# A change to a kernel

A Trainium2 kernel in raw Bass. Each change is traced through the code before it is run; then its result is given, and at the end why.

## The inputs

From the reference program:

~~~python
D_MODEL = 1024
BATCH = 1
SEQ = 256
DEPTH = 2
N_A = DEPTH // 2
N_B = DEPTH - N_A
GLA_HEADS = 4
GLA_QK = D_MODEL // 2
GLA_V = D_MODEL
GLA_HEAD_K = GLA_QK // GLA_HEADS
GLA_HEAD_V = GLA_V // GLA_HEADS
GATE_RANK = 16
GATE_TAU = 16.0
GLA_CHUNK = 64
GLA_IN = 2 * GLA_QK + 2 * GLA_V + GATE_RANK
SB_HEADS = 16
SB_HEAD_DIM = D_MODEL // SB_HEADS
BLOCK_Q = 128
D_FF = 4 * D_MODEL
DEEPNORM_ALPHA = (2.0 * DEPTH) ** 0.25
DEEPNORM_BETA = (8.0 * DEPTH) ** -0.25
LN_EPS = 1e-5
RMS_EPS = 1e-6
HEAD_DIM = 64
N_FOX_HEADS = D_MODEL // (2 * HEAD_DIM)
N_RET_HEADS = D_MODEL // (2 * HEAD_DIM)
FOX_WIDTH = N_FOX_HEADS * HEAD_DIM
RET_WIDTH = N_RET_HEADS * HEAD_DIM
MIX_WIDTH = FOX_WIDTH + RET_WIDTH
D_FF_2 = -(-8 * D_MODEL // (3 * 128)) * 128
CONV_WIDTH = 3
PLE_DIM = 256
Q_BLOCK = 128
RET_CHUNK = 128
ROPE_BASE = 10000.0
NORM_EPS = 1e-6
GN_EPS = 1e-5
IN_SIZES = (FOX_WIDTH, FOX_WIDTH, FOX_WIDTH, N_FOX_HEADS, RET_WIDTH, RET_WIDTH, RET_WIDTH, RET_WIDTH)
def setup_inputs(seed=0):
    out = dict(first_inputs(seed))
    for name, value in second_inputs(seed + 1).items():
        if name != "x":
            out[name + "_2"] = value
    return out
def setup_inputs(seed=0):
    import zlib
    import numpy as np
    out = dict(_drawn_inputs(seed))
    spreads = {}
    factors = {'gla_b_a': 4.48,
     'gla_norm_g': 8.0,
     'forget_bias_2': 25.52,
     'conv_b_2': 8.0,
     'ple_norm_w_2': 5.037}
    for name, (base, spread) in spreads.items():
        noise = np.random.default_rng([zlib.crc32(name.encode()), seed]).standard_normal(out[name].shape)
        drawn = base * np.exp(spread * noise) if base else spread * noise
        out[name] = __import__('jax').numpy.asarray(drawn.astype(out[name].dtype))
    for name, factor in factors.items():
        out[name] = (out[name] * factor).astype(out[name].dtype)
    return out
~~~

## The kernel

This version passes the check below. Parts that the changes do not touch are left out, as marked.

~~~python
import concourse.bass as bass
from concourse import mybir
from contextlib import ExitStack
import numpy as np
S = 256
D = 1024
NT = D // 128
FF = 4096
FF2 = 2816
DEPTH = 2
CW = 2048
N_UP = FF // 256
N_FF = FF2 // 256
FT = FF2 // 128
ALPHA = (2.0 * DEPTH) ** 0.25
LN_EPS, RMS_EPS = 1e-5, 1e-6
GN_EPS = LN_EPS
GLA_H, SB_H, FOX_H, RET_H = 4, 16, 8, 8
GLA_SCALE = 128 ** -0.5
C_GLA_IN = 0
C_GLA_O = C_GLA_IN + 12
C_MLP = [C_GLA_O + 4, 0]
C_SB_IN = C_MLP[0] + 2 * N_UP
C_SB_O = C_SB_IN + 12
# ... lines 25 to 27 left out
C_IN = [C_B2 + PER_B2 * n for n in range(DEPTH)]
C_OUT = [c + 14 for c in C_IN]
C_FFN = [c + 18 for c in C_IN]
C_PROJ = [c + 3 * N_FF for c in C_FFN]
C_GATE = [c + 1 for c in C_PROJ]
N_CHUNKS = C_B2 + PER_B2 * DEPTH
RAW, SPLIT = 6, 3
AHEAD = 2
FREE = dict(gla_in=0, mlp0=12, sb_in=12 + N_UP, mlp1=24 + N_UP, in0=24 + 2 * N_UP, in1=38 + 2 * N_UP)
ZERO = dict(mlp0=0, mlp1=1, ffn0=2, ffn1=3)
H_OF = {1: 0, 2: 4, 3: 8, 5: 12, 7: 16, 11: 18}
PV = dict(ln_g=0, ln_b=32, b_a=64, gla_g=68, attn_w=70, ffn_w=86, ple_w=102, fin_w=118, conv_w=126,
          conv_b=126 + 6 * FT)
NPV = 126 + 8 * FT
CONST = dict(ident=0, ones=128, blk=384, tri=512, neg=640, perm=768, scan=896, mask=1152, cos=1536, sin=1792, eps=2048)
NCONST = 2050
def build_program(nc, xT, wstream, wa1, wa2, wf, fbias, pT, params, consts, decay, out):
    f32, f32r = mybir.dt.float32, mybir.dt.float32r
    ALU, ACT = mybir.AluOpType, mybir.ActivationFunctionType
    ctx = ExitStack()
    with ctx:
        def sb(name, shape, dt=f32):
            return ctx.enter_context(nc.sbuf_tensor(name, shape, dt))
        def sem(name):
            return ctx.enter_context(nc.semaphore(name))
# ... lines 53 to 59 left out
        sq = sb("sq", [128, NT, S])
        qT = sb("qT", [128, NT, S])
        kT = sb("kT", [128, NT, S])
        v = sb("v", [128, 2, D])
        gT = sb("gT", [128, NT, S])
        hhi = sb("hhi", [128, 3, 2, S], f32r)
        hlo = sb("hlo", [128, 3, 2, S], f32r)
        misc = sb("misc", [128, 3072])
        cst = sb("cst", [128, NCONST])
        pv = sb("pv", [128, NPV])
        wa1_sb = sb("wa1_sb", [128, NT, 16])
        wa2_sb = sb("wa2_sb", [16, 512])
        wf_sb = sb("wf_sb", [128, DEPTH, NT, FOX_H])
        fb_sb = sb("fb_sb", [FOX_H, DEPTH])
        low_rank = sb("low_rank", [16, 3, S])
        a1_sb, cum = low_rank[:, 0, :], low_rank[0:FOX_H, :, :]
        r_col = sb("r_col", [128, 2])
        stat = sb("stat", [128, 4, 8])
        def const(name, n):
            return cst[:, CONST[name]:CONST[name] + n]
        def par(name, i):
            return pv[:, PV[name] + i:PV[name] + i + 1]
        ident, blk, tri, neg, perm = (const(n, 128) for n in ("ident", "blk", "tri", "neg", "perm"))
        ones = const("ones", 128)
        cosT, sinT, scanm, maskadd = const("cos", S), const("sin", S), const("scan", S), const("mask", 384)
        eps_col = {LN_EPS: const("eps", 1), RMS_EPS: const("eps", 2)[:, 1:2]}
        def flat(t):
            return t[:, :, :].rearrange("p t s -> p (t s)")
        yf, sqf, qf, kf, gf = (flat(t) for t in (y, sq, qT, kT, gT))
        rs = misc[:, 2048:3072]
        rs1 = misc[:, 2048:2304]
        dec = misc[:, 0:2048].rearrange("p (h s) -> p h s", h=RET_H)
        def wide(ap, n):
            return ap.unsqueeze(1).to_broadcast([ap.shape[0], n, ap.shape[1]])
        def pair(t, j):
            return t[:, 2 * j:2 * j + 2, :]
        def two(ap):
            return ap.rearrange("p (t s) -> p t s", t=2)
        acc = ctx.enter_context(nc.psum_tensor("acc", [128, NT, S], f32))
        ring = ctx.enter_context(nc.psum_tensor("ring", [128, 4, 512], f32))
        def bank(i):
            return ring[:, i, :]
        def acc_bank(i):
            return acc[:, 2 * i:2 * i + 2, :].rearrange("p t s -> p (t s)")
        def in_bank(j):
            return j if j < 4 else j % 2
        raw_in = [sem(f"raw_in{i}") for i in range(RAW)]
        hi_made, lo_made = sem("hi_made"), sem("lo_made")
        chunk_used = sem("chunk_used")
        gemm_free = sem("gemm_free")
        const_in, x_in, par_in, dec_in, p_in = (sem(n) for n in ("const_in", "x_in", "par_in", "dec_in", "p_in"))
        out_made, out_in = sem("out_made"), sem("out_in")
        acc_zero, acc_done, out_done = sem("acc_zero"), sem("acc_done"), sem("out_done")
        xh_made, x_made, h_made = sem("xh_made"), sem("x_made"), sem("h_made")
        y_made, mean_done, yc_made = sem("y_made"), sem("mean_done"), sem("yc_made")
        sq_made, var_done, rs_made = (sem(n) for n in ("sq_made", "var_done", "rs_made"))
        hid_cross, hid_sq, hid_hi, hid_lo = (sem(n) for n in ("hid_cross", "hid_sq", "hid_hi", "hid_lo"))
        a_cross, a_sum, g_cross, g_sum = (sem(n) for n in ("a_cross", "a_sum", "g_cross", "g_sum"))
        a_copied, conv_step, conv_made, gelu_made = (sem(n) for n in ("a_copied", "conv_step", "conv_made", "gelu_made"))
        prod_made, prod_hi, prod_lo = sem("prod_made"), sem("prod_hi"), sem("prod_lo")
        p_hi, p_lo, sig_made = sem("p_hi"), sem("p_lo"), sem("sig_made")
        wf_made, r_col_done, r_col_copied = sem("wf_made"), sem("r_col_done"), sem("r_col_copied")
        silu_made, sq_summed = sem("silu_made"), sem("sq_summed")
        z_scaled, gelu_scaled = sem("z_scaled"), sem("gelu_scaled")
        dve_own, act_own, pool_own = sem("dve_own"), sem("act_own"), sem("pool_own")
        (a1_done, a1_copied, gate_done, g_ln, g_cum, g_exp, g_kend, g_dec, g_attd, g_attc, g_attm, g_ktd, g_ktc,
         g_ud, g_st, g_od, g_sq, g_var, g_rs) = (sem("gla_" + n) for n in (
             "a1_done", "a1_copied", "gate_done", "ln", "cum", "exp", "kend", "dec", "attd", "attc", "attm",
             "ktd", "ktc", "ud", "st", "od", "sq", "var", "rs"))
        s_z, s_ln, s_sp, s_L, s_lw, s_w, s_wm, s_o = (sem("sb_" + n) for n in ("z", "ln", "sp", "L", "lw", "w", "wm", "o"))
        f_log, f_logit, f_ln, f_cum, f_z, f_mx, f_e, f_p, f_td, f_tc, f_o = (
            sem("fox_" + n) for n in ("log", "logit", "lnf", "cum", "z", "mx", "e", "p", "td", "tc", "o"))
        r_rot, r_rdy, r_s, r_m, r_o, r_c, r_mean, r_yc, r_sq, r_var, r_rs = (
            sem("ret_" + n) for n in ("rot", "rdy", "s", "m", "o", "c", "mean", "yc", "sq", "var", "rs"))
        class Own:
            def __init__(self, eng, s):
                self.eng, self.s, self.n = eng, s, 0
            def mark(self, ins):
                self.n += 1
                ins.then_inc(self.s, 1)
                return self.n
            def need(self, n):
                self.eng.wait_ge(self.s, n)
            def sync(self, ins):
                self.need(self.mark(ins))
        block = ctx.enter_context(nc.Block())
# ... lines 146 to 161 left out
        def cross_half(b):
            return ring[:, b:b + 2, 256:512]
        def main_half(b):
            return ring[:, b:b + 2, 0:256]
        def split_hi(act, c, m=0, per=RAW):
            if c >= N_CHUNKS:
                return
            act.wait_ge(raw_in[c % RAW], m * (16 * per // RAW) + 16 * (c // RAW + 1))
            if c >= SPLIT:
                act.wait_ge(chunk_used, m * per + (c - SPLIT + 1))
            act.copy(whi[:, c % SPLIT, :], raw[:, c % RAW, :]).then_inc(hi_made, 1)
        def split_lo(dve, c, m=0, per=RAW):
            if c >= N_CHUNKS:
                return
            dve.wait_ge(hi_made, m * per + (c + 1))
            if c >= SPLIT:
                dve.wait_ge(chunk_used, m * per + (c - SPLIT + 1))
            dve.tensor_tensor(wlo[:, c % SPLIT, :], raw[:, c % RAW, :], whi[:, c % SPLIT, :].bitcast(f32),
                              ALU.subtract).then_inc(lo_made, 1)
        @block.tensor
        def _(pe):
            def three(o, l1, l2, r1, r2, start, stop, **kw):
                pe.matmul(o, l1, r1, start=start, stop=False, **kw)
                pe.matmul(o, l1, r2, start=False, stop=False, **kw)
                return pe.matmul(o, l2, r1, start=False, stop=stop, **kw)
            def gemm(c, b, x_need=None, tokens_out=False, m=0):
                pe.wait_ge(lo_made, m * RAW + (c + 1))
                wh, wl = whi[:, c % SPLIT, :], wlo[:, c % SPLIT, :]
                outs = [bank(b)[:, t * 256:t * 256 + 256] for t in range(2)]
                if x_need is not None:
                    for k in range(NT):
                        if k % 2 == 0:
                            pe.wait_ge(x_made, 4 * x_need + k // 2 + 1)
                        for t in range(2):
                            w = slice(k * 256 + t * 128, k * 256 + t * 128 + 128)
                            mm = three(outs[t], wh[:, w], wl[:, w], xhi[:, k, :], xlo[:, k, :], k == 0 and t == 0,
                                       k == NT - 1, skip_group_check=True)
                    mm.then_inc(chunk_used, 1)
                    return
                for t in range(2):
                    for k in range(NT):
# ... lines 203 to 205 left out
                        else:
                            w = slice(k * 256 + t * 128, k * 256 + t * 128 + 128)
                            mm = three(outs[t], wh[:, w], wl[:, w], xhi[:, k, :], xlo[:, k, :], k == 0, k == NT - 1)
                mm.then_inc(chunk_used, 1)
            def wide_gemm(c, b, x_need=None, mc=0):
                pe.wait_ge(lo_made, mc + (c + 1))
                wh, wl = whi[:, c % SPLIT, :], wlo[:, c % SPLIT, :]
                order = ([(k, t) for k in range(NT) for t in range(2)] if x_need is not None else
                         [(k, t) for t in range(2) for k in range(NT)])
                for k, t in order:
# ... lines 216 to 220 left out
                    mm = pe.matmul(bank(b + t), wh[:, w], xs[:, k, :, :].rearrange("p a s -> p (a s)"), start=False,
                                   stop=k == NT - 1, skip_group_check=True)
                mm.then_inc(chunk_used, 1)
            def down(c, s, mc=0, last=False):
                pe.wait_ge(lo_made, mc + (c + 1))
                for k in range(2):
                    for t in range(NT):
                        w = slice(k * D + t * 128, k * D + t * 128 + 128)
                        mm = three(acc[:, t, :], whi[:, c % SPLIT, w], wlo[:, c % SPLIT, w], hhi[:, s, k, :],
                                   hlo[:, s, k, :], False, False, skip_group_check=True)
                        if last and k == 1 and t % 2 and t < NT - 1:
                            mm.then_inc(acc_done, 1)
                mm.then_inc(chunk_used, 1)
            def sums(src, made, base, o, done):
                for t in range(NT):
                    if t % 2 == 0:
                        pe.wait_ge(made, base + t // 2 + 1)
                    mm = pe.matmul(o, ones, src[:, t, :], start=(t == 0), stop=(t == NT - 1))
                mm.then_inc(done, 1)
            def layer_norm(n):
                sums(y, y_made, 4 * n, bank(0)[:, 0:S], mean_done)
                sums(sq, sq_made, 4 * n, bank(1)[:, 0:S], var_done)
            def squares_sum(n, o):
                pe.wait_ge(sq_summed, n + 1)
                pe.matmul(o, ones, sq[:, 0, :], start=True, stop=True).then_inc(var_done, 1)
            def ple_projection(c, L):
                pe.wait_ge(lo_made, c + 1)
                pe.wait_ge(p_lo, L + 1)
                for j in range(4):
                    pe.wait_ge(y_made, 4 * (6 + 3 * L) + j + 1)
                    for k in range(2):
                        for t in (2 * j, 2 * j + 1):
                            w = slice(k * D + t * 128, k * D + t * 128 + 128)
                            mm = three(acc[:, t, :], whi[:, c % SPLIT, w], wlo[:, c % SPLIT, w], hhi[:, 2, k, :],
                                       hlo[:, 2, k, :], k == 0 and t % 2 == 0, k == 1, skip_group_check=True)
                mm.then_inc(chunk_used, 1)
            def product(c, x_need):
                for j in range(4):
                    gemm(c + j, j, x_need if j == 0 else None)
            def product_by_rows(c0, X, before_high, after_first):
                for j in range(4):
# ... lines 262 to 264 left out
                    for half in range(2):
                        if j == 0 and half and before_high is not None:
                            pe.wait_ge(*before_high)
                        for k in range(2):
                            for t in range(4 * half, 4 * half + 4):
# ... lines 270 to 273 left out
                                if j == 3 and k == 1 and t % 2 and t < NT - 1:
                                    mm.then_inc(out_done, 1)
                    mm.then_inc(chunk_used, 1)
                    if j == 0 and after_first is not None:
                        after_first()
            def wide_product(c, n, free, x_need, tokens, between):
                for j in range(n):
                    if j >= 4:
                        pe.wait_ge(gemm_free, free + j - 3)
                    gemm(c + j, j % 4, x_need if j == 0 else None, j in tokens)
                    if j in between:
                        between[j]()
                pe.wait_ge(gemm_free, free + n)
# ... lines 287 to 290 left out
                def step(i, m=0):
                    cu = c0 + 2 * i - 1
                    if i > 1:
                        pe.wait_ge(gemm_free, m * 6 + (free + i - 1))
                    wide_gemm(cu, 2 * (i % 2), mc=m * 12)
                    pe.wait_ge(hid_lo, m * 6 + (h0 + i))
                    down(cu + 1, (i - 1) % 3, mc=m * 12)
# ... lines 298 to 304 left out
            def ffn(L, x_need):
# ... lines 306 to 321 left out
                down(c0 + 3 * N_FF - 1, (N_FF - 1) % 2, last=True)
            def head(h):
                return slice(64 * (h % 2), 64 * (h % 2) + 64)
            def scores(b, l, r):
                pe.matmul(b[:, 0:256], l[:, 0:128], r, start=True, stop=False, skip_group_check=True)
                return pe.matmul(b[:, 256:384], l[:, 128:256], r[:, 128:256], start=False, stop=False,
                                 skip_group_check=True)
            def values(t, h, col, W):
                o = acc[head(h), t, :]
                pe.matmul(o, v[:, 0, col:col + 64], W[:, 0:256], start=True, stop=False, skip_group_check=True)
                return pe.matmul(o[:, 128:256], v[:, 1, col:col + 64], W[:, 256:384], start=False, stop=True,
                                 skip_group_check=True)
            def gate_input():
                pe.wait_ge(x_in, 16)
                pe.wait_ge(par_in, 5 * 16)
                pe.wait_ge(const_in, 16)
                for k in range(NT):
                    mm = pe.matmul(acc[0:16, 0, :], wa1_sb[:, k, :], hT[:, k, :], start=(k == 0), stop=(k == NT - 1))
                mm.then_inc(a1_done, 1)
            def gate_logits():
                pe.wait_ge(a1_copied, 1)
                for h in range(GLA_H):
                    mm = pe.matmul(acc[:, 2 + h, :], wa2_sb[:, h * 128:h * 128 + 128], a1_sb,
                                   start=(h % 2 == 0), stop=True, skip_group_check=True)
                mm.then_inc(gate_done, 1)
# ... lines 347 to 375 left out
            def variance(h):
                pe.wait_ge(g_sq, h + 1)
                if h >= 2:
                    pe.wait_ge(g_rs, h - 1)
                for e in range(2):
                    mm = pe.matmul(bank(2 + h % 2)[:, 0:256], ones, kT[:, 2 * h + e, :],
                                   start=(e == 0), stop=(e == 1))
                mm.then_inc(g_var, 1)
# ... lines 384 to 404 left out
            for i in range(SB_H + 4):
                if i < SB_H:
                    h = i
                    if h >= 4:
                        pe.wait_ge(s_w, h - 3)
                    scores(bank(h % 4), kT[head(h), h // 2, :], qT[head(h), h // 2, :]).then_inc(s_z, 1)
                if 0 <= i - 2 < SB_H:
                    h = i - 2
# ... lines 413 to 426 left out
            for L in range(DEPTH):
                X = 6 + 4 * L
                def forget_logits():
                    if L == 0:
                        pe.wait_ge(wf_made, 1)
                    for k in range(NT):
                        mm = pe.matmul(acc[0:FOX_H, 0, :], wf_sb[:, L, k, :], hT[:, k, :], start=(k == 0),
                                       stop=(k == NT - 1))
                    mm.then_inc(f_log, 1)
                def scale_column():
                    pe.wait_ge(rs_made, 4 + 3 * L + 1)
                    for t in range(2):
                        mm = pe.matmul(acc[:, 4, t:t + 1], rs1[:, t * 128:t * 128 + 128], ident[:, 0:1],
                                       start=(t == 0), stop=True, skip_group_check=True)
                    mm.then_inc(r_col_done, 1)
                def rotate(n):
                    pe.wait_ge(gemm_free, FREE[f"in{L}"] + 8 + 2 * n)
                    if n == 0:
                        pe.wait_ge(r_col_copied, L + 1)
                    else:
                        pe.wait_ge(r_rdy, 2 * L + 1)
                    for t in range(4, NT):
                        mm = pe.matmul(acc[:, t, :], perm, (kT if n else qT)[:, t, :], start=(t % 2 == 0),
                                       stop=True, skip_group_check=True)
                    mm.then_inc(r_rot, 1)
                def fox_step(i):
                    done = FOX_H * L
                    if i < FOX_H:
                        h, b = i, bank(2)
                        if h == 0:
                            pe.wait_ge(f_cum, L + 1)
                            pe.wait_ge(gemm_free, FREE[f"in{L}"] + 4)
                        else:
                            pe.wait_ge(f_mx, done + h)
                        q, k, nc_h = qT[head(h), h // 2, :], kT[head(h), h // 2, :], y[0:FOX_H, h, :]
                        pe.matmul(b[:, 0:128], q[:, 0:128], k[:, 0:128], start=True, stop=False, skip_group_check=True)
                        pe.matmul(b[:, 128:384], q[:, 128:256], k, start=False, stop=False, skip_group_check=True)
                        pe.matmul(b[:, 0:128], ones[0:FOX_H, :], nc_h[:, 0:128], start=False, stop=False,
                                  skip_group_check=True)
                        pe.matmul(b[:, 128:384], ones[0:FOX_H, :], nc_h, start=False, stop=True,
                                  skip_group_check=True).then_inc(f_z, 1)
                    if 0 <= i - 1 < FOX_H:
                        h = i - 1
                        b, P = bank(3), sqf[:, (h % 3) * 384:(h % 3) * 384 + 384]
                        pe.wait_ge(f_p, done + h + 1)
                        if h >= 1:
                            pe.wait_ge(f_tc, done + h)
                        pe.transpose(b[:, 0:128], P[:, 0:128], ident)
                        pe.transpose(b[:, 128:256], P[:, 128:256], ident)
                        pe.transpose(b[:, 256:384], P[:, 256:384], ident).then_inc(f_td, 1)
                    if 0 <= i - 2:
                        h = i - 2
                        if h == 0:
                            pe.wait_ge(gemm_free, FREE[f"in{L}"] + 6)
                        pe.wait_ge(f_tc, done + h + 1)
                        values(h // 2, h, h * 64,
                               sqf[:, 1152 + (h % 2) * 384:1536 + (h % 2) * 384]).then_inc(f_o, 1)
                for j in range(14):
                    if j >= 4:
                        pe.wait_ge(gemm_free, FREE[f"in{L}"] + (j - 3 if j < 6 else j - 1))
                    gemm(C_IN[L] + j, in_bank(j), X if j == 0 else None, j in (4, 5, 10, 11))
                    if j == 0:
# ... lines 489 to 497 left out
                for i in range(RET_H + 2):
                    if i < RET_H:
                        h, t = i, 4 + i // 2
                        if h == 0:
                            pe.wait_ge(f_mx, FOX_H * (L + 1))
                            pe.wait_ge(r_rdy, 2 * L + 2)
                        if h == 1:
                            pe.wait_ge(f_tc, FOX_H * (L + 1))
                        if h == 2:
                            pe.wait_ge(gemm_free, FREE[f"in{L}"] + 14)
                        if h >= 4:
                            pe.wait_ge(r_m, RET_H * L + h - 3)
                        scores(bank((2 + h) % 4), kT[head(h), t, :], qT[head(h), t, :]).then_inc(r_s, 1)
                    if i >= 2:
                        h = i - 2
# ... lines 513 to 519 left out
                def variances():
                    for e in range(2):
                        pe.wait_ge(r_sq, 2 * L + e + 1)
                        pe.matmul(acc_bank(2 + e), blk, sqf[:, e * 512:e * 512 + 512], start=True,
                                  stop=True).then_inc(r_var, 1)
# ... lines 525 to 535 left out
        def _(act):
# ... lines 537 to 541 left out
            def x_high(X, src, waits):
                for j in range(4):
                    act.wait_ge(*waits(j))
                    act.copy(pair(xhi, j), src(j)).then_inc(xh_made, 1)
            def from_h(X):
                return lambda j: (h_made, H_OF[X] + j + 1)
            def squares(n, src, made, base):
                for j in range(4):
                    act.wait_ge(made, base + j + 1)
                    act.activation(pair(sq, j), pair(src, j), ACT.Square).then_inc(sq_made, 1)
            def power(r, psum, scale, eps):
                own.sync(act.activation(r, psum, ACT.Ln, bias=eps_col[eps], scale=scale))
                return act.activation(r, r, ACT.Exp, scale=-0.5)
            def inverse_root(n, psum, eps):
                act.wait_ge(var_done, n + 1)
                power(rs1, psum, 1 / D, eps).then_inc(rs_made, 1)
            def ln_part(n):
                squares(n, y, yc_made, 4 * n)
                inverse_root(n, bank(1)[:, 0:S], LN_EPS)
            def weighted_high(n, w, i0, j):
                act.wait_ge(y_made, 4 * (4 + n) + j + 1)
                for t in (2 * j, 2 * j + 1):
                    ins = act.activation(xhi[:, t, :], hT[:, t, :], ACT.Copy, scale=par(w, i0 + t))
                ins.then_inc(xh_made, 1)
            def squares_of_h(n):
                squares(4 + n, hT, y_made, 4 * (4 + n))
            def evacuate(c, n, dest, between):
                for j in range(n):
                    split_hi(act, c + j + AHEAD)
                    act.wait_ge(chunk_used, c + j + 1)
                    d, func, scale = dest(j)
                    if func is None:
                        act.copy(d, two(bank(j % 4))).then_inc(gemm_free, 1)
                    else:
                        act.activation(d, two(bank(j % 4)), func, scale=scale).then_inc(gemm_free, 1)
                    if j in between:
                        between[j]()
            def v_part(j):
                return v[:, :, j * 256:j * 256 + 256]
            def ahead(c, n):
                for j in range(n):
                    split_hi(act, c + j + AHEAD)
            def mlp(n):
                c0, free, h0 = C_MLP[n], FREE[f"mlp{n}"], N_UP * n
                def crossed(c, i, m=0):
                    act.wait_ge(chunk_used, m * 12 + (c + 1))
                    act.copy(pair(qT, i % 3), cross_half(2 * (i % 2))).then_inc(hid_cross, 1)
                def high(i, m=0):
                    s = i % 3
                    act.wait_ge(hid_sq, m * 6 + (h0 + i + 1))
                    act.copy(hhi[:, s, :, :], pair(qT, s)).then_inc(hid_hi, 1)
                def step(i, m=0):
                    cu = c0 + 2 * i - 1
                    split_hi(act, cu + AHEAD, m, 12)
                    crossed(cu, i, m)
                    high(i, m)
                    split_hi(act, cu + 1 + AHEAD, m, 12)
# ... lines 599 to 607 left out
            def ffn(L):
                c0, b = C_FFN[L], N_FF * L
                def gelu(i, m=0):
                    s = i % 2
                    act.wait_ge(conv_made, m * 2 + (b + i + 1))
                    act.activation(kf[:, 1024 + s * 512:1536 + s * 512], kf[:, s * 512:s * 512 + 512],
                                   ACT.Gelu).then_inc(gelu_made, 1)
                def a_crossed(c, i, m=0):
                    act.wait_ge(chunk_used, m * RAW + (c + 1))
                    act.copy(two(yf[:, 0:512]), cross_half(0)).then_inc(a_cross, 1)
                def g_crossed(c, i, m=0):
                    act.wait_ge(chunk_used, m * RAW + (c + 1))
                    act.copy(two(yf[:, 512:1024]), cross_half(2)).then_inc(g_cross, 1)
                def high(i, m=0):
                    s = i % 2
                    act.wait_ge(prod_made, m * 2 + (b + i + 1))
                    act.copy(hhi[:, s, :, :], two(gf[:, s * 512:s * 512 + 512])).then_inc(prod_hi, 1)
# ... lines 625 to 642 left out
            def load_exp_ln():
                act.preload_act_table_set("natural_log_exp_and_others")
# ... lines 645 to 648 left out
            def a1_copy():
                act.wait_ge(a1_done, 1)
                act.copy(a1_sb, acc[0:16, 0, :]).then_inc(a1_copied, 1)
            def gate_ln():
                act.wait_ge(gate_done, 1)
                act.wait_ge(par_in, 5 * 16)
                for h in range(GLA_H):
                    n = own.mark(act.activation(sqf[:, h * 256:h * 256 + 256], acc[:, 2 + h, :], ACT.Abs,
                                                bias=par("b_a", h)))
                own.need(n)
                own.sync(act.activation(sqf[:, 0:1024], sqf[:, 0:1024], ACT.Exp, scale=-1.0))
                act.activation(sqf[:, 0:1024], sqf[:, 0:1024], ACT.Ln, bias=1.0).then_inc(g_ln, 1)
            def gate_exp():
                act.wait_ge(g_cum, 2)
                act.activation(yf[:, 0:1024], yf[:, 0:1024], ACT.Exp, scale=1 / 16).then_inc(g_exp, 1)
                act.activation(sqf[:, 0:1024], yf[:, 1024:2048], ACT.Exp, scale=1 / 16).then_inc(g_exp, 1)
                act.activation(sqf[:, 1024:2048], yf[:, 1024:2048], ACT.Exp, scale=-1 / 16).then_inc(g_exp, 1)
            def gla_dest(j):
                if j < 4:
                    return pair(qT if j < 2 else kT, j % 2), None, None
                if j < 8:
                    return v_part(j - 4), None, None
                return pair(gT, j - 8), ACT.Silu, 1.0
# ... lines 672 to 680 left out
            def squares_of_o(h):
                act.wait_ge(g_od, h + 1)
                act.activation(pair(kT, h), pair(acc, h), ACT.Square).then_inc(g_sq, 1)
            def inverse_root_of_o(h):
                act.wait_ge(g_var, h + 1)
                power(rs[:, h * 256:h * 256 + 256], bank(2 + h % 2)[:, 0:256], 1 / 256, RMS_EPS).then_inc(g_rs, 1)
            def high_of_o(h):
                act.wait_ge(h_made, H_OF[1] + h + 1)
                act.copy(pair(xhi, h), pair(y, h)).then_inc(xh_made, 1)
# ... lines 690 to 704 left out
            def sb_dest(j):
                if j < 4:
                    return pair(kT, j), None, None
                if j < 8:
                    return v_part(j - 4), None, None
                return pair(qT, j - 8), ACT.Copy, 0.125
# ... lines 711 to 734 left out
            for L in range(DEPTH):
                X = 6 + 4 * L
# ... lines 737 to 745 left out
                def forget_ln():
                    act.wait_ge(f_logit, L + 1)
                    own.sync(act.activation(cum[:, 0, :], cum[:, 1, :], ACT.Abs, bias=fb_sb[:, L:L + 1]))
                    own.sync(act.activation(cum[:, 0, :], cum[:, 0, :], ACT.Exp, scale=-1.0))
                    act.activation(cum[:, 0, :], cum[:, 0, :], ACT.Ln, bias=1.0).then_inc(f_ln, 1)
                def p_high():
                    act.wait_ge(p_in, 16 * (L + 1))
                    act.copy(hhi[:, 2, :, :], two(gf[:, 1024:1536])).then_inc(p_hi, 1)
# ... lines 754 to 760 left out
                def v_evacuate(j, part):
                    act.wait_ge(chunk_used, C_IN[L] + j + 1)
                    act.wait_ge(gemm_free, FREE[f"in{L}"] + j)
                    act.wait_ge(r_col_copied, L + 1)
                    dest, b = v_part(part), bank(in_bank(j))
                    own.mark(act.activation(dest[:, 0, :], b[:, 0:256], ACT.Copy, scale=r_col[:, 0:1]))
                    act.activation(dest[:, 1, :], b[:, 256:512], ACT.Copy, scale=r_col[:, 1:2]).then_inc(gemm_free, 1)
                for j in range(4, 14):
# ... lines 769 to 778 left out
                    if i < FOX_H:
                        h = i
                        P = sqf[:, (h % 3) * 384:(h % 3) * 384 + 384]
# ... lines 782 to 841 left out
        def _(dve):
            own = Own(dve, dve_own)
            def x_low(X, src, js=range(4)):
                for j in js:
                    dve.wait_ge(xh_made, 4 * X + j + 1)
                    dve.tensor_tensor(pair(xlo, j), src(j), pair(xhi, j).bitcast(f32), ALU.subtract).then_inc(x_made, 1)
            def ahead(c, n):
                for j in range(n):
                    split_lo(dve, c + j + AHEAD)
            def zero_acc(s, n):
                dve.wait_ge(s, n)
                dve.memset(acc[:, :, :], 0.0).then_inc(acc_zero, 1)
            def residual(j, psum):
                dve.scalar_tensor_tensor(pair(y, j), pair(hT, j), ALPHA, psum, ALU.mult, ALU.add).then_inc(y_made, 1)
# ... lines 856 to 874 left out
            def weighted_low(X, w, i0, js=range(4)):
                for j in js:
                    dve.wait_ge(xh_made, 4 * X + j + 1)
                    for t in (2 * j, 2 * j + 1):
                        ins = dve.scalar_tensor_tensor(xlo[:, t, :], hT[:, t, :], par(w, i0 + t),
                                                       xhi[:, t, :].bitcast(f32), ALU.mult, ALU.subtract)
                    ins.then_inc(x_made, 1)
            def sum_squares(n):
                dve.wait_ge(sq_made, 4 * (4 + n) + 4)
                own.sync(dve.tensor_tensor(sq[:, 0:4, :], sq[:, 0:4, :], sq[:, 4:8, :], ALU.add))
                own.sync(dve.tensor_tensor(sq[:, 0:2, :], sq[:, 0:2, :], sq[:, 2:4, :], ALU.add))
                dve.tensor_tensor(sq[:, 0, :], sq[:, 0, :], sq[:, 1, :], ALU.add).then_inc(sq_summed, 1)
            def final_norm():
                dve.wait_ge(rs_made, 4 + 6 + 1)
                for j in range(4):
                    for t in (2 * j, 2 * j + 1):
                        ins = dve.scalar_tensor_tensor(y[:, t, :], hT[:, t, :], par("fin_w", t), rs1, ALU.mult, ALU.mult)
                    ins.then_inc(out_made, 1)
            def mlp(n):
                c0, free, h0 = C_MLP[n], FREE[f"mlp{n}"], N_UP * n
                def hidden(i, m=0):
                    s = i % 3
                    dve.wait_ge(hid_cross, m * 6 + (h0 + i + 1))
                    dve.tensor_tensor(pair(kT, s), main_half(2 * (i % 2)), pair(qT, s), ALU.add).then_inc(gemm_free, 1)
                    dve.wait_ge(gemm_free, m * 6 + (free + i + 1))
                    dve.scalar_tensor_tensor(pair(qT, s), pair(kT, s), 0.0, pair(kT, s), ALU.max,
                                             ALU.mult).then_inc(hid_sq, 1)
                    dve.wait_ge(hid_sq, m * 6 + (h0 + i + 1))
                    dve.wait_ge(hid_hi, m * 6 + (h0 + i + 1))
                    dve.tensor_tensor(hlo[:, s, :, :], pair(qT, s), hhi[:, s, :, :].bitcast(f32),
                                      ALU.subtract).then_inc(hid_lo, 1)
                def step(i, m=0):
                    cu = c0 + 2 * i - 1
                    split_lo(dve, cu + AHEAD, m, 12)
                    hidden(i, m)
                    split_lo(dve, cu + 1 + AHEAD, m, 12)
# ... lines 911 to 918 left out
            def rows_ready(inst, c, j):
                if j < 3:
                    dve.wait_ge(out_done, 3 * inst + j + 1)
                else:
                    dve.wait_ge(chunk_used, c + 4)
            def acc_ready(inst, c, j):
                if j < 3:
                    dve.wait_ge(acc_done, 3 * inst + j + 1)
                else:
                    dve.wait_ge(chunk_used, c + 1)
            def ffn(L):
# ... lines 930 to 932 left out
                def a_part(c, i, m=0):
                    s = i % 2
                    at, half = yf[:, 1024:1536], yf[:, 0:512]
                    dve.wait_ge(a_cross, m * 2 + (b + i + 1))
                    dve.tensor_tensor(two(at), main_half(0), two(half), ALU.add).then_inc(a_sum, 1)
                    dve.wait_ge(a_sum, m * 2 + (b + i + 1))
                    pad = qf[:, s * 516:s * 516 + 516].rearrange("p (t s) -> p t s", t=2)
                    dve.tensor_tensor(pad[:, :, 2:258], two(at), wide(rs1, 2), ALU.mult).then_inc(a_copied, 1)
# ... lines 941 to 957 left out
                def gated(c, i, m=0):
                    s = i % 2
                    dve.wait_ge(gelu_made, m * 2 + (b + i + 1))
                    a = two(kf[:, 1024 + s * 512:1536 + s * 512])
                    dve.tensor_tensor(a, a, wide(rs1, 2), ALU.mult).then_inc(gelu_scaled, 1)
                    dve.wait_ge(g_cross, m * 2 + (b + i + 1))
                    dve.tensor_tensor(two(yf[:, 1536:2048]), main_half(2), two(yf[:, 512:1024]), ALU.add).then_inc(g_sum, 1)
                    dve.wait_ge(gelu_scaled, m * 2 + (b + i + 1))
                    dve.wait_ge(g_sum, m * 2 + (b + i + 1))
                    dve.tensor_tensor(gf[:, s * 512:s * 512 + 512], kf[:, 1024 + s * 512:1536 + s * 512],
                                      yf[:, 1536:2048], ALU.mult).then_inc(prod_made, 1)
                def low(i, m=0):
                    s = i % 2
                    dve.wait_ge(prod_made, m * 2 + (b + i + 1))
                    dve.wait_ge(prod_hi, m * 2 + (b + i + 1))
                    dve.tensor_tensor(hlo[:, s, :, :], two(gf[:, s * 512:s * 512 + 512]), hhi[:, s, :, :].bitcast(f32),
                                      ALU.subtract).then_inc(prod_lo, 1)
                split_lo(dve, c0 + AHEAD)
                dve.wait_ge(rs_made, 4 + 3 * L + 2)
# ... lines 977 to 999 left out
            for L in range(DEPTH):
                w = pv[:, PV["attn_w"] + 8 * L:PV["attn_w"] + 8 * L + 8].unsqueeze(2).to_broadcast([128, NT, FOX_H])
                ins = dve.tensor_tensor(wf_sb[:, L, :, :], wf_sb[:, L, :, :], w, ALU.mult)
            ins.then_inc(wf_made, 1)
            for h in range(GLA_H):
                n = own.mark(dve.tensor_scalar(yf[:, h * 256:h * 256 + 256], acc[:, 2 + h, :], par("b_a", h), 0.0,
# ... lines 1006 to 1015 left out
            dve.tensor_tensor(yf[:, 0:1024].rearrange("p (a c) -> p a c", c=64), b3[:, :, 63:64].to_broadcast([128, 16, 64]),
                              b3, ALU.subtract).then_inc(g_cum, 1)
            for c in (3, 4, 5):
                split_lo(dve, c + AHEAD)
            dve.wait_ge(gemm_free, 4)
            dve.wait_ge(g_exp, 1)
            for h in range(GLA_H):
                dve.tensor_tensor(kT[:, 4 + h, :], kT[:, h, :], y[:, h, :], ALU.mult).then_inc(g_kend, 1)
            split_lo(dve, 6 + AHEAD)
            dve.wait_ge(g_exp, 3)
# ... lines 1026 to 1030 left out
            for n in range(3):
                dve.wait_ge(g_ud, n + 1)
                for h in range(GLA_H):
# ... lines 1034 to 1037 left out
                    else:
                        d = sqf[:, h * 256 + n * 64 + 63:h * 256 + n * 64 + 64]
                        ins = dve.scalar_tensor_tensor(misc[:, at:at + 256], misc[:, at - 1024:at - 768], d, u,
                                                       ALU.mult, ALU.add)
                ins.then_inc(g_st, 1)
                dve.wait_ge(g_st, n + 1)
            split_lo(dve, C_GLA_O + AHEAD)
            for h in range(GLA_H):
                dve.wait_ge(g_rs, h + 1)
                own.sync(dve.tensor_tensor(pair(y, h), pair(acc, h), wide(rs[:, h * 256:h * 256 + 256], 2), ALU.mult))
                for e in range(2):
                    t = 2 * h + e
                    ins = dve.scalar_tensor_tensor(y[:, t, :], y[:, t, :], par("gla_g", e), gT[:, t, :],
                                                   ALU.mult, ALU.mult)
                ins.then_inc(h_made, 1)
                if h:
                    x_low(1, lambda i: pair(y, i), [h - 1])
            x_low(1, lambda i: pair(y, i), [GLA_H - 1])
            zero_acc(x_made, 8)
            def after_product(c, n):
                for j in range(4):
                    split_lo(dve, c + j + AHEAD)
                    dve.wait_ge(chunk_used, c + j + 1)
                    residual(j, two(bank(j)))
            def after_mlp(n):
                for j in range(4):
                    acc_ready(ZERO[f"mlp{n}"], C_MLP[n] + 2 * N_UP - 1, j)
                    residual(j, pair(acc, j))
# ... lines 1066 to 1090 left out
            def add_to_h(j, psum):
                dve.tensor_tensor(pair(hT, j), pair(hT, j), psum, ALU.add).then_inc(y_made, 1)
            for L in range(DEPTH):
                X = 6 + 4 * L
# ... lines 1095 to 1097 left out
                sum_squares(3 * L)
                split_lo(dve, C_IN[L] + AHEAD)
                dve.wait_ge(rs_made, 4 + 3 * L + 1)
                dve.wait_ge(f_log, L + 1)
                dve.tensor_tensor(cum[:, 1, :], acc[0:FOX_H, 0, :], rs1[0:FOX_H, :], ALU.mult).then_inc(f_logit, 1)
                def scaled(j, dest, scale=1.0):
                    dve.wait_ge(chunk_used, C_IN[L] + j + 1)
                    if j in (6, 12):
                        dve.wait_ge(gemm_free, FREE[f"in{L}"] + j)
                    dve.scalar_tensor_tensor(dest, two(bank(in_bank(j))), scale, wide(rs1, 2), ALU.mult,
                                             ALU.mult).then_inc(gemm_free, 1)
                scaled(0, pair(qT, 0), 0.125)
                split_lo(dve, C_IN[L] + 1 + AHEAD)
                dve.wait_ge(f_ln, L + 1)
                own.sync(dve.tensor_scalar(cum[:, 1, :], cum[:, 1, :], fb_sb[:, L:L + 1], 0.0, ALU.add, ALU.min))
                own.sync(dve.tensor_tensor(cum[:, 1, :], cum[:, 1, :], cum[:, 0, :], ALU.subtract))
                own.sync(dve.tensor_tensor_scan(cum[:, 2, :], cst[0:FOX_H, CONST["ones"]:CONST["ones"] + S], cum[:, 1, :],
                                                0.0, ALU.mult, ALU.add))
                dve.scalar_tensor_tensor(y[0:FOX_H, :, :], wide(cum[:, 2, :], FOX_H), -1.0,
                                         ident[0:FOX_H, 0:FOX_H].unsqueeze(2).to_broadcast([FOX_H, FOX_H, S]),
                                         ALU.mult, ALU.mult).then_inc(f_cum, 1)
                scaled(1, pair(qT, 1), 0.125)
                for j in (2, 3):
                    split_lo(dve, C_IN[L] + j + AHEAD)
                    scaled(j, pair(kT, j - 2))
                split_lo(dve, C_IN[L] + 4 + AHEAD)
                def rotary(n):
                    t, turned = (kT if n else qT)[:, 4:8, :], gT[:, 0:4, :]
                    dve.wait_ge(r_rot, 2 * L + n + 1)
                    own.mark(dve.tensor_tensor(t, t, wide(cosT, 4), ALU.mult))
                    own.sync(dve.tensor_tensor(turned, acc[:, 4:8, :], wide(sinT, 4), ALU.mult))
                    dve.tensor_tensor(t, t, turned, ALU.add).then_inc(r_rdy, 1)
                for j in range(4, 14):
                    h, st = j - 4, stat[:, (j - 4) % 4, :]
                    P = sqf[:, (h % 3) * 384:(h % 3) * 384 + 384]
                    if 6 <= j < 8:
                        scaled(j, pair(qT, j - 4))
                    elif 8 <= j < 10:
                        scaled(j, pair(kT, j - 6), 0.125)
# ... lines 1137 to 1139 left out
                    if h < FOX_H:
                        b = bank(2)
                        dve.wait_ge(f_z, FOX_H * L + h + 1)
                        if h >= 3:
                            dve.wait_ge(f_td, FOX_H * L + h - 2)
                        own.mark(dve.tensor_tensor_reduce(P[:, 0:128], b[:, 0:128], maskadd[:, 0:128], 1.0, -3.0e38,
                                                          ALU.add, ALU.max, st[:, 0:1]))
                        own.sync(dve.tensor_tensor_reduce(P[:, 128:384], b[:, 128:384], maskadd[:, 128:384], 1.0, -3.0e38,
                                                          ALU.add, ALU.max, st[:, 1:2]))
                        dve.tensor_scalar(st[:, 2:4], st[:, 0:2], -1.0, None, ALU.mult).then_inc(f_mx, 1)
                    if j < 13:
                        split_lo(dve, C_IN[L] + j + 1 + AHEAD)
                    if h < FOX_H:
                        dve.wait_ge(f_e, FOX_H * L + h + 1)
                        own.sync(dve.reciprocal(st[:, 6:8], st[:, 4:6]))
                        dve.tensor_scalar(P[:, 0:128], P[:, 0:128], st[:, 6:7], None, ALU.mult)
                        dve.tensor_scalar(P[:, 128:384], P[:, 128:384], st[:, 7:8], None, ALU.mult).then_inc(f_p, 1)
                    if j in (8, 10):
                        rotary((j - 8) // 2)
                    if j == 9:
                        dve.wait_ge(p_hi, L + 1)
                        dve.tensor_tensor(hlo[:, 2, :, :], two(gf[:, 1024:1536]), hhi[:, 2, :, :].bitcast(f32),
                                          ALU.subtract).then_inc(p_lo, 1)
                dve.wait_ge(dec_in, 16)
                for h in range(RET_H):
# ... lines 1165 to 1203 left out
                for j in range(4):
                    if j < 3:
                        split_lo(dve, C_GATE[L] + j + AHEAD)
                    if j == 0:
                        dve.wait_ge(rs_made, 4 + 3 * L + 3)
                    dve.wait_ge(chunk_used, C_GATE[L] + j + 1)
                    dve.tensor_tensor(pair(kT, j), two(bank(j)), wide(rs1, 2), ALU.mult).then_inc(z_scaled, 1)
                    if j == 3 and L + 1 < DEPTH:
                        weighted_low(X + 4, "attn_w", 8 * L + 8, (0, 1))
# ... lines 1213 to 1216 left out
        @block.gpsimd
        def _(pool):
            own = Own(pool, pool_own)
            for t in range(2):
                pool.wait_ge(g_attc, t + 1)
                a = sqf[:, 1024 + t * 512:1536 + t * 512]
                own.sync(pool.affine_select(out=a, in_=a, compare_op=ALU.is_ge, fill=0.0, base=0,
                                            pattern=[[0, 4], [1, 128]], channel_multiplier=-1))
                b = a.rearrange("p (h c) -> p h c", h=4)[:, :, 64:128]
                pool.affine_select(out=b, in_=b, compare_op=ALU.is_ge, fill=0.0, base=-64,
                                   pattern=[[0, 4], [0, 64]], channel_multiplier=1).then_inc(g_attm, 1)
            def strict(buf):
                d = buf.rearrange("p (b s) -> p b s", b=3)[:, 0:3:2, :]
                return pool.affine_select(out=d, in_=d, compare_op=ALU.is_gt, fill=0.0, base=0,
                                          pattern=[[0, 2], [1, 128]], channel_multiplier=-1)
            for i in range(SB_H + 2):
                if i < SB_H:
                    pool.wait_ge(s_sp, i + 1)
                    strict(yf[:, (i % 2) * 384:(i % 2) * 384 + 384]).then_inc(s_L, 1)
                if i >= 2:
                    h = i - 2
                    pool.wait_ge(s_w, h + 1)
                    strict(sqf[:, (h % 3) * 384:(h % 3) * 384 + 384]).then_inc(s_wm, 1)
def _tiles(a, n=None):
    return np.ascontiguousarray(a.reshape(-1, 128, a.shape[-1]).transpose(1, 0, 2))
def _cols(w):
    n = w.shape[1] // 256
    return w.reshape(NT, 128, n, 256).transpose(2, 1, 0, 3).reshape(n, 128, CW)
def _rows(w):
    n = w.shape[0] // 256
    return w.reshape(n, 2, 128, D).transpose(0, 2, 1, 3).reshape(n, 128, CW)
def _stream(i):
    w = i["gla_w_in"][0]
    parts = [_cols(w[:, 0:3072]), _rows(i["gla_w_o"][0])]
    def mlp(n):
        up, down = _cols(i["mlp_w_up"][n]), _rows(i["mlp_w_down"][n])
        parts.append(up[0:1])
        for s in range(1, N_UP):
            parts.extend([up[s:s + 1], down[s - 1:s]])
        parts.append(down[N_UP - 1:])
    mlp(0)
    parts.extend([_cols(i["kv_w"]), _cols(i["sb_w_q"][0]), _cols(i["sb_w_o"][0])])
# ... lines 1259 to 1272 left out
def _params(i):
    def c(a):
        return np.asarray(a).reshape(-1, 128).T
    return np.ascontiguousarray(np.concatenate([
        c(i["ln_g"]), c(i["ln_b"]), c(i["gla_b_a"]), c(i["gla_norm_g"]), c(i["attn_norm_w_2"]), c(i["ffn_norm_w_2"]),
        c(i["ple_norm_w_2"]), c(i["final_norm_w_2"]), c(i["conv_w_2"]), c(i["conv_b_2"])], axis=1))
def _constants():
# ... lines 1280 to 1287 left out
    parts = dict(ident=p == f, ones=np.ones((128, 256)), blk=p // 64 == f // 64, tri=-(p >= f).astype(float),
                 neg=-np.ones((128, 128)), perm=perm, scan=scan,
                 mask=np.concatenate([causal, np.zeros((128, 128)), causal], axis=1), cos=np.cos(ang), sin=np.sin(ang),
                 eps=np.tile([LN_EPS, RMS_EPS], (128, 1)))
    assert list(parts) == list(CONST)
    return np.concatenate([np.asarray(a, np.float32) for a in parts.values()], axis=1)
def _decays():
    gamma = 1.0 - np.exp2(-5.0 - np.arange(RET_H))
    i, j = np.arange(S)[None, None, :], np.arange(128)[:, None, None]
    lg = np.log1p(-np.exp2(-5.0 - np.arange(RET_H)))[None, :, None]
    t = np.where(i >= j, np.exp(lg * np.maximum(i - j, 0)), 0.0)
    return t.reshape(128, RET_H * S).astype(np.float32)
def kernel(**inputs):
# ... lines 1301 to 1316 left out
    aps = {n: nc.dram_tensor(n, a.shape, mybir.dt.from_np(a.dtype), kind="ExternalInput").ap() for n, a in arrays.items()}
    aps["out"] = nc.dram_tensor("out", (128, NT, S), mybir.dt.float32, kind="ExternalOutput").ap()
# ... lines 1319 to 1322 left out
~~~

## The check

Each version is built for the chip and then run in the instruction-level simulator with its race detector on. The run must end, and the outputs must be finite and agree with the reference within bounds. A version can fail by a data race, a semaphore race, a deadlock, NaN or inf, wrong values, a read of memory that it has not written, or a refusal by the build. The simulator fills memory that was never written with NaN and refuses most reads of bytes that still belong to an earlier tile.

## Change 1, to the kernel above

~~~diff
--- before.py
+++ after.py
@@ -75,6 +75,8 @@
         a1_sb, cum = low_rank[:, 0, :], low_rank[0:FOX_H, :, :]
         r_col = sb("r_col", [128, 2])
         stat = sb("stat", [128, 4, 8])
+        pick = hhi[0:40, 0:2, :, :].rearrange("p a b (c m) -> p (a b c) m", m=128)
+        cum_hl = hlo[0:40, 0, 0, :]
         def const(name, n):
             return cst[:, CONST[name]:CONST[name] + n]
         def par(name, i):
@@ -121,6 +123,7 @@
         wf_made, r_col_done, r_col_copied = sem("wf_made"), sem("r_col_done"), sem("r_col_copied")
         silu_made, sq_summed = sem("silu_made"), sem("sq_summed")
         z_scaled, gelu_scaled = sem("z_scaled"), sem("gelu_scaled")
+        pick_made = sem("pick_made")
         dve_own, act_own, pool_own = sem("dve_own"), sem("act_own"), sem("pool_own")
         (a1_done, a1_copied, gate_done, g_ln, g_cum, g_exp, g_kend, g_dec, g_attd, g_attc, g_attm, g_ktd, g_ktc,
          g_ud, g_st, g_od, g_sq, g_var, g_rs) = (sem("gla_" + n) for n in (
@@ -458,12 +461,12 @@
                             pe.wait_ge(gemm_free, FREE[f"in{L}"] + 4)
                         else:
                             pe.wait_ge(f_mx, done + h)
-                        q, k, nc_h = qT[head(h), h // 2, :], kT[head(h), h // 2, :], y[0:FOX_H, h, :]
+                        q, k = qT[head(h), h // 2, :], kT[head(h), h // 2, :]
                         pe.matmul(b[:, 0:128], q[:, 0:128], k[:, 0:128], start=True, stop=False, skip_group_check=True)
                         pe.matmul(b[:, 128:384], q[:, 128:256], k, start=False, stop=False, skip_group_check=True)
-                        pe.matmul(b[:, 0:128], ones[0:FOX_H, :], nc_h[:, 0:128], start=False, stop=False,
+                        pe.matmul(b[:, 0:128], pick[:, h, :], cum_hl[:, 0:128], start=False, stop=False,
                                   skip_group_check=True)
-                        pe.matmul(b[:, 128:384], ones[0:FOX_H, :], nc_h, start=False, stop=True,
+                        pe.matmul(b[:, 128:384], pick[:, h, :], cum_hl[:, :], start=False, stop=True,
                                   skip_group_check=True).then_inc(f_z, 1)
                     if 0 <= i - 1 < FOX_H:
                         h = i - 1
@@ -1113,9 +1116,10 @@
                 own.sync(dve.tensor_tensor(cum[:, 1, :], cum[:, 1, :], cum[:, 0, :], ALU.subtract))
                 own.sync(dve.tensor_tensor_scan(cum[:, 2, :], cst[0:FOX_H, CONST["ones"]:CONST["ones"] + S], cum[:, 1, :],
                                                 0.0, ALU.mult, ALU.add))
-                dve.scalar_tensor_tensor(y[0:FOX_H, :, :], wide(cum[:, 2, :], FOX_H), -1.0,
-                                         ident[0:FOX_H, 0:FOX_H].unsqueeze(2).to_broadcast([FOX_H, FOX_H, S]),
-                                         ALU.mult, ALU.mult).then_inc(f_cum, 1)
+                dve.wait_ge(pick_made, L + 1)
+                own.sync(dve.tensor_scalar(cum_hl[0:FOX_H, :], cum[:, 2, :], -1.0, None, ALU.mult))
+                dve.scalar_tensor_tensor(cum_hl[32:32 + FOX_H, :], cum[:, 2, :], -1.0, cum_hl[0:FOX_H, :].bitcast(f32),
+                                         ALU.mult, ALU.subtract).then_inc(f_cum, 1)
                 scaled(1, pair(qT, 1), 0.125)
                 for j in (2, 3):
                     split_lo(dve, C_IN[L] + j + AHEAD)
@@ -1237,6 +1241,15 @@
                     h = i - 2
                     pool.wait_ge(s_w, h + 1)
                     strict(sqf[:, (h % 3) * 384:(h % 3) * 384 + 384]).then_inc(s_wm, 1)
+            for L in range(DEPTH):
+                pool.wait_ge(chunk_used, C_IN[L] - 5 if L else C_IN[L])
+                own.mark(pool.memset(pick.bitcast(f32), 0.0))
+                own.sync(pool.memset(cum_hl.bitcast(f32), 0.0))
+                for a in (0, 32):
+                    r = slice(a, a + FOX_H)
+                    ins = pool.tensor_copy(pick[r, :, :], ident[r, r].unsqueeze(2).to_broadcast([FOX_H, FOX_H, 128]))
+                    if a:
+                        ins.then_inc(pick_made, 1)
 def _tiles(a, n=None):
     return np.ascontiguousarray(a.reshape(-1, 128, a.shape[-1]).transpose(1, 0, 2))
 def _cols(w):
~~~

### Trace

1. The diff in order.
   - It names `pick` over `hhi[0:40, 0:2]` and `cum_hl` over `hlo[0:40, 0, 0, :]`, both f32r, with no new storage.
   - It adds the semaphore `pick_made`.
   - In `fox_step`, the two bias matmuls into `bank(2)` change from `ones[0:FOX_H, :]` and `y[0:8, h]` (fp32, K=8) to `pick[:, h, :]` and `cum_hl` (f32r, K=40).
   - On DVE, the diagonal write into `y` goes. A wait on `pick_made`, a high part at partitions 0-7 and a low part at 32-39 replace it, and `f_cum` moves to the last of them.
   - On Pool, each layer gets a wait on `chunk_used`, two memsets and two copies of `ident` blocks.

2. Shapes. `hhi` is [128,3,2,256]. The slice [40,2,2,256] has element strides a=512, b=256, c=128, so (a b c) merges into 8 groups of 128: `pick` is [40,8,128]. `cum_hl` is [40,256]. `pick[:, h, :]` is a [40,128] stationary operand and `cum_hl[:, 0:128]` a [40,128] moving one. The outputs `b[:, 0:128]` and `b[:, 128:384]` are 128 and 256 wide within one 2 KiB bank. These agree.

3. Values. For a=0, `ident[0:8, 0:8].unsqueeze(2)` broadcast to [8,8,128] gives pick[p,h,m] = 1 when p = h. For a=32, `ident[32:40, 32:40]` gives pick[32+p,h,m] = 1 when p = h. Rows 8-31 are zero in both operands through the memsets, so no stale hidden activations multiply in.
   For h=0 the product is row 0 plus row 32; for h=3, 3 plus 35; for h=7, 7 plus 39. Row h holds round(-cum) and row 32+h holds -cum minus that rounding: `-1.0`, `ALU.mult`, `ALU.subtract` gives (cum·-1) − hi. The sum is -cum[h] for every output partition, which is what the old diagonal gave. Ones and zeros are exact in any float format, and the low part carries the rounding remainder, so precision stays near that of the three-product split used by the weight products.

4. Does the memset destroy data that PE still reads, for L=0? The wait is `chunk_used` ≥ `C_IN[0]`, that is `C_B2`. Each chunk increments once, at its last matmul, and the counts in `split_hi` and `evacuate` use the same absolute numbering. `hhi` slots 0-2 serve mlp steps 0 to 15 (`i % 3`). In `_stream`, `down[N_UP - 1:]` ends the mlp, so chunk `C_IN[0]-1` should be that last `down`; the line defining `C_B2` is left out. The TensorE page of the Trainium skill says that MATMULs complete in program order, so the full count covers every earlier read of `hhi` and `hlo`. ACT's and DVE's earlier writes precede those matmuls through `hid_lo`. The overwrite is ordered.

5. For L=1, the wait is `C_IN[1] - 5`. Layer 0's chunks are 14 input, 4 output, 33 ffn, 1 projection and 4 gate: 56. With `PER_B2` of that size (its line is left out), `C_IN[1]-5` equals `C_PROJ[0]`. Thus chunks through `C_FFN[0]+32` are used, and that one is `down(c0 + 3 * N_FF - 1, ...)`, the last reader of slots 0 and 1. The projection may still be running, but it reads `hhi[:, 2, k, :]` and `hlo[:, 2, k, :]`, and `pick` stops at slot 1. Layer 0's own reads of `pick` came earlier on PE. No overlap remains.

6. Does a later writer hit `pick` before the last bias matmul? ffn's `high` writes `hhi[:, s]` with s = 0 or 1 after `prod_made`, which DVE raises in `gated`. DVE has by then passed `wait_ge(f_z, FOX_H * L + h + 1)` for h=7, and `f_z` sits on the last bias matmul of that head. DVE's own `low` writes to `hlo` follow the same wait. `p_high` uses slot 2 only. Closed by that `f_z` wait.

7. Pool ordering. The Pool page of the skill warns that consecutive Pool instructions are no barrier between the cores. The two memsets are marked and `own.sync` requires both: the Pool count is 2 after the GLA loop, so the needs are 4 and then, for L=1, 6. The copies overwrite memset bytes only after that. The two copies touch disjoint partitions, on cores 0 and 2. Only the a=32 copy raises `pick_made`; the page says that completion needs all eight cores, idle ones included, and core 0 reaches its part of that instruction after its share of the a=0 copy. Thus `pick_made` covers both.

8. `ident` is read by Pool with no wait on `const_in`. PE's `gate_input` waits for `const_in` at 16 and later raises `chunk_used`, on which Pool waits. The path is transitive and closed.

9. DVE sequence. The scan is `own.sync`ed, then `pick_made` ≥ L+1 puts the memset of `cum_hl` before DVE's writes. The high write is synced before the low one reads it back through `bitcast(f32)`. The low write's two SBUF inputs both start at partition 0, so the quadrant hang condition does not arise; the output alone starts at 32, which the held model treats as a case that waits, not a refused one. `f_cum` follows both writes, and PE waits on `f_cum` at h=0. PE's reads of Pool's bytes are covered through DVE's wait.

10. Deadlock? Pool leaves its stick-breaking loop once `s_w` reaches 16. At L=0 it needs only chunks already consumed before `forget_logits`; at L=1 only ffn chunks. Neither depends on the `pick_made` increment that Pool makes after it. DVE stalls on `pick_made` while PE goes on to its own waits, so no cycle forms. `chunk_used` is raised by PE alone and `pick_made` by Pool alone, so no foreign increment can satisfy either wait.

11. The removed write to `y[0:8]`: its only printed reader was `nc_h`, now gone. Later `y` data come from fresh writes, among them those in ffn and `final_norm`. No wait lost its producer, since `f_cum` is still raised once per layer.

12. PE legality. Both operands of each new matmul are f32r, like `whi` with `xhi`. For odd h the score uses rows 64-127 and the bias rows 0-39 into one bank. Could this be the row-tile collision that the PSUM page warns of? The old bias used rows 0-7 after the same rows 64-127, and now the bias may occupy a 64-row tile, the same tiling mode as the score. The printed lines place no wait between them. The skill calls such writes a hazard only when the two matmuls run in different row tiles of one mode at once; whether a 40-row f32r matmul is placed as a 64-row tile is not shown. This stays open as a chip risk and does not appear as an unordered pair between engines.

13. The memsets write f32r storage through an fp32 view, with zero, which needs no rounding. Whether the builder demands an f32r producer for every byte of an f32r operand is not stated; this also stays open. The other producers of `pick` and `cum_hl` write them as f32r.

14. Weighing: reuse, zero rows, arithmetic and waits all close. The riskiest new access is Pool's memset over `hhi` slots 0 and 1 at L=1, closed by `pool.wait_ge(chunk_used, C_IN[L] - 5 if L else C_IN[L])`. What remains are the row tiles of odd heads and the fp32-view memset. The forecast is a pass.

Verdict before the run: it passes the check (chance of passing: 75 in 100).

### Result

The version failed with a data race.

~~~text
PsumBankConflict: PSUM bank conflict (core 0): PE WRITE(ring) and the earlier PE WRITE(ring) both use PSUM bank 6, partitions 0-31, and nothing orders them: the earlier instruction is PE instruction #4665 and engine PE is only synchronized with PE instructions through #4615. PSUM collision: two Tensor Engine matmuls from different row tiles (stationary operands at SBUF partitions 64 and 0, tiling mode 64x128) write the same PSUM bank quadrant (partitions 0-127 and 0-127) without ordering. The PE array runs different row tiles of one tiling mode concurrently; on trn2 this is NRT error 1004 (PSUM_COLLISION) at 4 or more fp32 columns per matmul and silently wrong sums at 1-2 columns.
Prior Instruction I-4232 :  PE Matmult out=[dt.float32@ring_set+1152:[[2048, 128], [1, 256]]] in=[dt.float32@kT_set+131072:[[2048, 64], [1, 256]], dt.float32@qT_set+131200:[[2048, 64], [1, 128]]] start_tensor_calc=False stop_tensor_calc=False tile_size=(64, 128) tile_position=(64, 0) 
Current Instruction I-4233 :  PE Matmult out=[dt.float32@ring_set+1024:[[2048, 128], [1, 128]]] in=[dt.float32r@hlo_set:[[1536, 40], [1, 128]], dt.float32r@hhi_set+128:[[1536, 40], [1, 128]]] start_tensor_calc=False stop_tensor_calc=False tile_size=(64, 128) tile_position=(0, 0) 
~~~

## Trying a fix

Step 12 left this open: at h=1, I-4232, the score on `kT` rows 64-127, and I-4233, the 40-row bias, take 64x128 row tiles 64 and 0 into bank 6. Moving the low rows to 64-71 spans both row tiles, leaving that shared mode.

~~~diff
--- before.py
+++ after.py
@@ -76,6 +76,6 @@
         r_col = sb("r_col", [128, 2])
         stat = sb("stat", [128, 4, 8])
-        pick = hhi[0:40, 0:2, :, :].rearrange("p a b (c m) -> p (a b c) m", m=128)
-        cum_hl = hlo[0:40, 0, 0, :]
+        pick = hhi[0:72, 0:2, :, :].rearrange("p a b (c m) -> p (a b c) m", m=128)
+        cum_hl = hlo[0:72, 0, 0, :]
         def const(name, n):
             return cst[:, CONST[name]:CONST[name] + n]
@@ -1119,5 +1119,5 @@
                 dve.wait_ge(pick_made, L + 1)
                 own.sync(dve.tensor_scalar(cum_hl[0:FOX_H, :], cum[:, 2, :], -1.0, None, ALU.mult))
-                dve.scalar_tensor_tensor(cum_hl[32:32 + FOX_H, :], cum[:, 2, :], -1.0, cum_hl[0:FOX_H, :].bitcast(f32),
+                dve.scalar_tensor_tensor(cum_hl[64:64 + FOX_H, :], cum[:, 2, :], -1.0, cum_hl[0:FOX_H, :].bitcast(f32),
                                          ALU.mult, ALU.subtract).then_inc(f_cum, 1)
                 scaled(1, pair(qT, 1), 0.125)
@@ -1246,5 +1246,5 @@
                 own.mark(pool.memset(pick.bitcast(f32), 0.0))
                 own.sync(pool.memset(cum_hl.bitcast(f32), 0.0))
-                for a in (0, 32):
+                for a in (0, 64):
                     r = slice(a, a + FOX_H)
                     ins = pool.tensor_copy(pick[r, :, :], ident[r, r].unsqueeze(2).to_broadcast([FOX_H, FOX_H, 128]))
~~~

A 72-row contraction should occupy the whole 128-row array, so no bias matmul shares the score's 64x128 mode in another row tile. The memsets now zero rows 8-63 in both operands, and the copies still follow `own.sync`. No count, wait or storage total changes. The remaining risks are the accuracy of the f32r sum and a second fault hidden behind the first, since the run stopped in layer 0; both seem modest. Chance of passing: 87 in 100.

The patched version passed the check.

The run confirms that the 72-row bias no longer conflicts with the odd heads' scores, that no second fault followed in either layer, and that the outputs, with the f32r sum in them, stay within bounds; it was not run on a chip. No message prints the tile of the 72-row matmul: that it takes the whole array is inferred from its row count, and the pass agrees with it. The patch cures the fault without a new wait. It keeps the whole change and gives up only some compactness: `pick` and `cum_hl` now cover 72 partitions, with zeros in rows 8-63. No other printed place needs the same mending.

## Why change 1 failed

The PSUM page's rule decides the case: TensorE writes from different row tiles of one tiling mode into one bank and quadrant must be ordered, even when their columns are disjoint. The former bias had 8 rows, likely a 32-row tile and so another mode, which would explain why the kernel passed before the change. The page measured error 1004 from 4 columns up, so with 256 and 128 columns a run of the failing version on a chip should end with that error (not run).

The trace in hindsight. Step 12 reached the place and then left it, saying that the 64-row placement "is not shown" and that the pair "does not appear as an unordered pair between engines". The PSUM page's row-tile rule concerns two TensorE writes, so a second engine is not needed. The 64-row placement was the one to expect: the TensorE page aligns row groups to 32, and the advanced page names 32 and 64 tiles. Forty rows fit no 32-row tile, so a 64-row tile is the smallest that holds them, and the odd score's 64 rows at partition 64 take the upper 64-row tile. The message prints `tile_size=(64, 128)` for both.

Step 14 is then false where it says that the waits all close and ranks Pool's memset as the riskiest access: the bias matmul of odd heads was the access that needed order and had none.

Step 7 is false in one detail: the copy at 32 runs on core 0, since cores count from the operand's start partition. Both copies therefore run on core 0 in order, and its conclusion about `pick_made` stands. Step 13's doubt met no build refusal, and the patched version keeps those memsets.

To carry over. When a change alters the row count or start partition of a matmul that writes into a shared PSUM bank, work out its row tile and tiling mode and those of every TensorE write to the same bank and quadrant that no wait separates from it, for odd and even heads alike. Different row tiles of one mode that write the same bank and quadrant need a wait or an explicit drain between them, or a change that puts them in one row tile, in different banks or quadrants, or in a shape that takes them out of that mode.
